# A change to a kernel

A Trainium2 kernel in Tile. Each change is traced through the code before it is run; then its result is given, and at the end why.

## The inputs

From the reference program:

~~~python
D_MODEL = 1024
BATCH = 1
SEQ = 1024
DEPTH = 1
DEC_BATCH = 8
DEC_SEQ = 4
PAST_LEN = 2048
PAGE_SIZE = 128
HEAD_DIM = 64
N_HEADS_ATTN = 8
N_HEADS_RWKV = 8
C_ATTN = N_HEADS_ATTN * HEAD_DIM
C_RWKV = N_HEADS_RWKV * HEAD_DIM
DILATIONS = ((128, 1), (512, 4), (2048, 16))
MAX_WINDOW = 2048
N_BUCKETS = 32
MAX_DISTANCE = 2048
LORA_DECAY = 32
LORA_ICLR = 32
LORA_GATE = 64
COLS_RWKV = 3 * C_RWKV + LORA_DECAY + LORA_ICLR + LORA_GATE
D_IN = 3 * C_ATTN + COLS_RWKV
PEER_HEADS = 8
PEER_KEYS = 128
PEER_EXPERTS = PEER_KEYS * PEER_KEYS
PEER_QDIM = 256
PEER_HALF = PEER_QDIM // 2
PEER_TOPK = 16
PEER_CHUNK = 256
NORM_EPS = 1e-6
GN_EPS = 64e-5
NEG_INF = -1e30
ATTN_SCALE = HEAD_DIM ** -0.5
kernel_name = 'hymba_dilated_rwkv7_peer_step'
~~~

The reference program's inputs, by name, type and shape:

~~~text
x_prompt: float32 [1, 1024, 1024]
x_sample: float32 [8, 4, 1024]
c_prompt: float32 [1, 1024]
c_sample: float32 [8, 1024]
cache_k_win: float32 [1, 8, 2048, 8, 64]
cache_v_win: float32 [1, 8, 2048, 8, 64]
state_wkv: float32 [1, 8, 8, 64, 64]
state_shift: float32 [1, 8, 1664]
ada_w: float32 [1, 1024, 6144]
ada_b: float32 [1, 6144]
norm1_g: float32 [1, 1024]
norm2_g: float32 [1, 1024]
w_in: float32 [1, 1024, 3200]
q_norm_g: float32 [1, 64]
k_norm_g: float32 [1, 64]
rel_bias: float32 [32, 8]
mu_shift: float32 [1, 1664]
w0: float32 [1, 512]
w_w2: float32 [1, 32, 512]
a0: float32 [1, 512]
w_a2: float32 [1, 32, 512]
w_g2: float32 [1, 64, 512]
k_k: float32 [1, 512]
k_a: float32 [1, 512]
r_k: float32 [1, 8, 64]
lnx_g: float32 [1, 512]
lnx_b: float32 [1, 512]
w_out: float32 [1, 1024, 1024]
w_peer_q: float32 [1, 1024, 2048]
peer_sub_keys: float32 [1, 8, 2, 128, 128]
expert_u: float32 [1, 16384, 1024]
expert_v: float32 [1, 16384, 1024]
~~~

## The kernel

This version passes the check below. Parts that the changes do not touch are left out, as marked.

~~~python
import itertools
import math
from contextlib import ExitStack
import numpy as np
import concourse.bass as bass
import concourse.tile as tile
from concourse import mybir
from concourse._compat import with_exitstack
FT = mybir.dt.float32
FR = mybir.dt.float32r
I32 = mybir.dt.int32
U32 = mybir.dt.uint32
AF = mybir.ActivationFunctionType
OP = mybir.AluOpType
AX = mybir.AxisListType
D = 1024
T = 1024
NS = 32
N = T + NS
NT = T // 128
KD = D // 128
H = 8
C = 64
WA = 512
CR = 1664
NCR = CR // 128
DIN = 3 * WA + CR
NQ = 2048
TOPK = 16
BIG = -1.0e30
FAR = 384
NEAR = 512
NKEY = FAR + NEAR
NKS = NKEY + NS
# ... lines 35 to 40 stand in the diff
    safe = np.maximum(d, 1) / 16
    large = 16 + (np.log(safe) / math.log(2048 / 16) * 16).astype(np.int64)
    return np.where(d < 16, d, np.minimum(large, 31))
def _mult(d):
    d = np.asarray(d)
    m = ((d >= 0) & (d <= 128)).astype(np.int64)
    m += (d >= 0) & (d <= 512) & (d % 4 == 0)
    m += (d >= 0) & (d <= 2048) & (d % 16 == 0)
    return m
def _shape_constants():
    f = np.float32
    i = np.arange(128)
    out = {}
    out["ident"] = np.eye(128, dtype=f)
    out["flip"] = np.eye(128, dtype=f)[::-1]
    same64 = (i[:, None] // 64) == (i[None, :] // 64)
    strict = (same64 & (i[:, None] < i[None, :])).astype(f)
    incl = (same64 & (i[:, None] <= i[None, :])).astype(f)
    out["mask_a"] = strict
    out["mask_r"] = incl
    same32 = (i[:, None] // 32) == (i[None, :] // 32)
    out["mask_o"] = (same64 & ~same32 & (i[:, None] < i[None, :])).astype(f)
    out["mask_bd"] = same64.astype(f)
    s4 = (i[:, None] // 4) == (i[None, :] // 4)
    out["bsel"] = np.stack([((2 * p + i[:, None] // 64) == np.arange(8)[None, :]) for p in range(4)], 1).reshape(128, 32).astype(f)
# ... lines 66 to 71 stand in the diff
    b = _bucket(np.maximum(d, 0))
    tab = np.zeros((33, 1152), f)
    tab[:32] = (b[None] == np.arange(32)[:, None]) & (m[None] > 0)
    tab[32] = np.where(m > 0, np.log(np.maximum(m, 1)), BIG)
    out["btab"] = tab
    pos = np.concatenate([(16 * np.arange(FAR // 4)[:, None] + np.arange(4)[None]).ravel(),
                          np.arange(2048 - NEAR, 2048)])
    oh = np.zeros((4, 32, NKS), f)
    lm = np.full((2, 4, 4, NKS), BIG, f)
    for s in range(4):
        d = 2048 + s - pos
        m = _mult(d)
        bb = _bucket(np.maximum(d, 0))
        oh[s, :, :NKEY] = (bb[None] == np.arange(32)[:, None]) & (m[None] > 0)
        lm[:, :, s, :NKEY] = np.where(m > 0, np.log(np.maximum(m, 1)), BIG)
        for b in range(8):
            for s2 in range(4):
                d = s - s2
                if d >= 0:
                    oh[s, _bucket(d), NKEY + 4 * b + s2] = 1.0
                    lm[b // 4, b % 4, s, NKEY + 4 * b + s2] = math.log(float(_mult(d)))
    out["soh"] = oh.reshape(128, NKS)
# ... lines 94 to 96 left out
PAR = {"mu": NCR, "a0": 4, "kk": 4, "ka": 4, "rk": 4, "lg": 4, "lb": 4, "n1": KD}
# ... lines 98 to 106 left out
def tile_hybrid_step(ctx, tc, ins, outs):
    nc = tc.nc
    A = ins
    ve, sc, gp, te, sy = nc.vector, nc.scalar, nc.gpsimd, nc.tensor, nc.sync
    def open_pool(es, name, side="left"):
        return es.enter_context(tc.tile_pool(name=name, bufs=1, side=side, reuse_waits="tile"))
    def open_psum(es, name, **tags):
        pool = es.enter_context(tc.tile_pool(name=name, bufs=1, space=bass.MemoryType.PSUM, reuse_waits="tile"))
        def bank(tag, n=512):
            return pool.tile([128, n], FT, tag=tag, name=tag, bufs=tags[tag])
        return bank
    const = open_pool(ctx, "const")
    dram = ctx.enter_context(tc.tile_pool(name="dram", bufs=1, space=bass.MemoryType.DRAM))
    def load(pool, name, shape=None, src=None):
        src = A["c_" + name] if src is None else src
        t = pool.tile(list(shape or src.shape), FT, name="c_" + name)
        sy.dma_start(t, src)
        return t
    def split(src, hi, lo):
        sc.copy(hi, src)
        ve.tensor_tensor(lo, src, hi.bitcast(FT), op=OP.subtract)
    def mm3(out, l, r, first, last):
        te.matmul(out, l[0], r[0], start=first, stop=False)
        te.matmul(out, l[0], r[1], start=False, stop=False)
        te.matmul(out, l[1], r[0], start=False, stop=last)
    ident = load(const, "ident")
    flip = load(const, "flip")
    def transpose_flipped(out, x):
        te.matmul(out, x, flip, start=True, stop=True)
# ... lines 136 to 145 left out
        ve.tensor_tensor(z, y, y, op=OP.mult)
        ve.scalar_tensor_tensor(z, v, -0.5, z, op0=OP.mult, op1=OP.mult)
        ve.scalar_tensor_tensor(y, z, 1.5, y, op0=OP.add, op1=OP.mult)
        return y
    par = load(const, "par", src=A["par"])
# ... lines 151 to 153 left out
    def weave(*streams):
        live = [[g, max(n, 1), 0] for g, n in streams]
        while live:
            s = min(live, key=lambda s: (s[2] + 0.5) / s[1])
            try:
                next(s[0])
                s[2] += 1
                yield
            except StopIteration:
                live.remove(s)
    def run(g):
        for _ in g:
            pass
    mod_d = dram.tile([9, 6 * D], FT, name="mod_d")
    qkv_d = [dram.tile([NT + 1, 128, WA], FT, name=f"{x}_d") for x in "qkv"]
    pb_d = dram.tile([NCR, 128, N + 1], FT, name="pb_d")
    mix_d = dram.tile([KD, 128, N], FT, name="mix_d")
    x1_d = dram.tile([NT + 1, 128, D], FT, name="x1_d")
    h2_d = dram.tile([NT + 1, 128, D], FT, name="h2_d")
    wq_d = dram.tile([16, 128, KD, 128], FT, name="wq_d")
    bias_d = dram.tile([H, 1152], FT, name="bias_d")
    eids = [const.tile([128, 128], I32, name=f"eid{i}") for i in range(NT + 1)]
    gates = [const.tile([128, 128], FT, name=f"gate{i}") for i in range(NT + 1)]
    def col0(i):
        return NS + 128 * i if i < NT else 0
    def rows(i):
        return 128 if i < NT else NS
    def mod_rows(pool, seg, i, tag, n, bufs=1):
        t = pool.tile([128, D], FT, tag=tag, name=tag, bufs=bufs)
        o = seg * D
        if i < NT:
            sy.dma_start(t, _ap(mod_d, o, [[0, 128], [1, D]]))
        else:
            for b in range(8):
                sy.dma_start(t[4 * b:4 * b + 4, :], _ap(mod_d, (1 + b) * 6 * D + o, [[0, 4], [1, D]]))
        return t
    ab1 = const.tile([128, 2, KD, 9], FT, name="ab1")
    lastc = const.tile([128, NCR, 9], FT, name="lastc")
    qmask = const.tile([128, 2], FT, name="qmask")
    mask_bd = load(const, "mask_bd")
    scT = const.tile([128, KD, 32], FT, name="scT")
    def ada_rows(pa, pp, r, bufs):
        ps = pp("ada")
        for k in range(KD):
            for g in range(4):
                w = pa.tile([128, 512], FT, tag="adaw", name="adaw", bufs=bufs)
                c0 = (4 * r + g) * 512
                gp.dma_start(w, A["ada_w"][k * 128:(k + 1) * 128, c0:c0 + 512])
                te.matmul(ps[32 * g:32 * g + 32, :], scT[:, k], w, start=(k == 0), stop=(k == KD - 1),
# ... lines 203 to 206 left out
        for g in range(4):
            c0 = (4 * r + g) * 512
            sy.dma_start(bias[32 * g:32 * g + 32, :], _ap(A["ada_b"], c0, [[0, 32], [1, 512]]))
        md = pa.tile([128, 512], FT, tag="md", name="md", bufs=2)
        ve.tensor_tensor(md, ps, bias, op=OP.add)
        for g in range(4):
            c0 = (4 * r + g) * 512
            sy.dma_start(mod_d[:, c0:c0 + 512], md[32 * g:32 * g + 9, :])
        if r == 0:
            pt = pp("ada")
            for j in range(4):
                te.transpose(pt[:, j * 128:(j + 1) * 128], md[:, j * 128:(j + 1) * 128], ident)
            v = pt.rearrange("p (j g b) -> p g j b", j=4, g=4)
            for g in range(2):
                sc.copy(ab1[:, 1, 4 * g:4 * g + 4, :], v[:, g, :, :9])
# ... lines 222 to 225 left out
    eh = ExitStack()
    hpb = open_pool(eh, "hpb")
    hT_b = [hpb.tile([128, KD, 512], FR, name=f"hTb{s}") for s in range(2)]
    ea = ExitStack()
    hpa = open_pool(ea, "hpa")
    hT_a = [hpa.tile([128, KD, cols_a], FR, name=f"hTa{s}") for s in range(2)]
    with ExitStack() as es:
        pa = open_pool(es, "norm1")
        pp = open_psum(es, "norm1p", ada=1, tr=4)
        cT = load(pa, "cT", src=A["cT"])
        gp.memset(scT, 0.0)
        sc.activation(scT[:, :, :9], cT, AF.Silu)
        x_all = pa.tile([128, NT + 1, D], FT, name="x_all")
        ss = pa.tile([128, NT + 1], FT, name="ss")
        ve.memset(ss, 1.0)
        for i in range(NT):
            sy.dma_start(x_all[:, i], A["x"][NS + 128 * i:NS + 128 * (i + 1), :])
        sy.dma_start(x_all[:NS, NT], A["x"][:NS, :])
        run(ada_rows(pa, pp, 0, 8))
        for i in range(NT + 1):
            n = rows(i)
            junk = pa.tile([128, D], FT, tag="junk", name="junk", bufs=1)
            sc.activation(junk[:n], x_all[:n, i], AF.Square, accum_out=ss[:n, i:i + 1])
        rstd = rsqrt(pa, ss, 1.0 / D, 1e-6, [128, NT + 1], "rstd")
        for i in range(NT + 1):
            n = rows(i)
            sc.activation(x_all[:n, i], x_all[:n, i], AF.Identity, scale=rstd[:n, i:i + 1])
        pt = pp("tr")
        for k in range(KD):
            te.transpose(pt[:, k * 32:(k + 1) * 32], x_all[:NS, NT, k * 128:(k + 1) * 128], ident[:NS, :NS])
        hs = pa.tile([128, KD, 8, 4], FT, name="hs")
        ve.tensor_tensor(hs, pt[:, :256].rearrange("p (k b s) -> p k b s", k=KD, b=8),
                         ab1[:, 0, :, 1:, None].to_broadcast([128, KD, 8, 4]), op=OP.mult)
        ve.tensor_tensor(hs, hs, ab1[:, 1, :, 1:, None].to_broadcast([128, KD, 8, 4]), op=OP.add)
        split(hs.rearrange("p k b s -> p k (b s)"), hT_a[0][:, :, :NS], hT_a[1][:, :, :NS])
        for hT, t4, c0 in ((hT_a, 0, NS), (hT_b, 1, 0)):
            for k in range(KD):
                pt = pp("tr")
                for j in range(4):
                    te.transpose(pt[:, j * 128:(j + 1) * 128], x_all[:, 4 * t4 + j, k * 128:(k + 1) * 128], ident)
                hf = pa.tile([128, 512], FT, tag="hf", name="hf", bufs=2)
                sc.activation(hf, pt, AF.Identity, scale=ab1[:, 0, k, 0:1], bias=ab1[:, 1, k, 0:1])
                split(hf, hT[0][:, k, c0:c0 + 512], hT[1][:, k, c0:c0 + 512])
    def project(pw, pp, hT, tiles, blocks):
        ssq = pw.tile([128, 5, H], FT, tag="ssq", name="ssq", bufs=2)
        kg = pw.tile([128, C], FT, name="kg")
        sy.dma_start(kg, _ap(A["k_norm_g"], 0, [[0, 128], [1, C]]))
        first = tiles[0][0] == NT
        def w_group(c0, n):
            w = pw.tile([128, KD, 256], FT, tag="w", name="w", bufs=1)
            sy.dma_start(w[:, :, :n], _ap(A["w_in"], c0, [[DIN, 128], [128 * DIN, KD], [1, n]]))
            wh = pw.tile([128, KD, 256], FR, tag="wh", name="wh", bufs=2)
            wl = pw.tile([128, KD, 256], FR, tag="wl", name="wl", bufs=2)
            split(w[:, :, :n], wh[:, :, :n], wl[:, :, :n])
            return wh, wl
        for cg in (6, 2, 3, 0, 1, 4, 5):
            nch = 2 if cg < 6 else 1
            wh, wl = w_group(3 * WA + cg * 256, nch * 128)
            for cc in range(nch):
                ch = 2 * cg + cc
                pb = pw.tile([128, cols_a], FT, tag="pb", name="pb", bufs=2)
                for c0, n in blocks:
                    ps = pp("pj")
                    for k in range(KD):
                        mm3(ps[:, :n], [t[:, k, cc * 128:(cc + 1) * 128] for t in (wh, wl)],
                            [t[:, k, c0:c0 + n] for t in hT], k == 0, k == KD - 1)
                        if k == 3:
                            yield
                    sc.copy(pb[:, c0:c0 + n], ps[:, :n])
                    yield
                if first:
                    sy.dma_start(pb_d[ch, :, :NS], pb[:, :NS])
                    sy.dma_start(pb_d[ch, :, NS + 1:NS + 513], pb[:, NS:])
                    ve.tensor_copy(lastc[:, ch, 1:9], pb[:, 3:NS:4])
                else:
                    sy.dma_start(pb_d[ch, :, NS + 513:], pb[:, :512])
                    ve.tensor_copy(lastc[:, ch, 0:1], pb[:, 511:512])
        for which in (1, 0, 2):
            row = pw.tile([128, 5, WA], FT, tag="row", name="row", bufs=1)
            if which < 2:
                ve.memset(ssq, 1.0)
            for half in range(2):
                wh, wl = w_group(which * WA + half * 256, 256)
                for ti, (i, c0) in enumerate(tiles):
                    n = rows(i)
                    ps = pp("pj")
                    for k in range(KD):
                        mm3(ps[:, :256], [t[:, k, c0:c0 + 128] for t in hT], [wh[:, k], wl[:, k]],
                            k == 0, k == KD - 1)
                    sc.copy(row[:n, ti, half * 256:half * 256 + 256], ps[:n, :256])
# ... lines 316 to 323 left out
            for ti, (i, c0) in enumerate(tiles):
                n = rows(i)
                v = row[:n, ti].rearrange("p (h c) -> p h c", h=H)
# ... lines 327 to 330 left out
                if which:
                    nm = "kv"[which - 1]
                    sy.dma_start(outs[nm + "_p"][128 * i:128 * (i + 1), :] if i < NT else outs[nm + "_s"], row[:n, ti])
                sy.dma_start(qkv_d[which][i, :n, :], row[:n, ti])
            yield
        if not first:
            shr = pw.tile([128, 5, WA], FT, tag="row", name="shr", bufs=1).rearrange("p a b -> p (a b)")[:9, :CR]
            for c4 in range(4):
                n = min(4, NCR - 4 * c4)
                pt = pp("pj")
                for j in range(n):
                    te.transpose(pt[:9, j * 128:(j + 1) * 128], lastc[:, 4 * c4 + j], ident)
                sc.copy(shr[:, c4 * 512:c4 * 512 + n * 128], pt[:9, :n * 128])
# ... lines 344 to 346 left out
    def delta_consts(rc):
        for x in ("mask_a", "mask_r", "mask_o", "bsel", "halves"):
            R[x] = load(rc, x)
        R["wlora"] = load(rc, "wlora", src=A["wlora"])
# ... lines 351 to 361 left out
        for t_ in R["S"] + R["BK"] + R["Vz"] + [R["BD"]]:
            gp.memset(t_, 0.0)
# ... lines 364 to 371 left out
    def log_decay(pool, pp, lt, c0, n):
        ps = pp("rw")
        te.matmul(ps[:n, :], lt[:, c0:c0 + n], R["wlora"][:, 0], start=True, stop=True)
# ... lines 375 to 380 left out
        ps = pp("rw")
# ... lines 382 to 386 left out
    def spread(pool, pp, rn, p, n, nj):
# ... lines 388 to 407 left out
        pt = pp("rw")
# ... lines 409 to 413 left out
        ve.tensor_tensor(o, o, bv, op=OP.add)
        ve.tensor_tensor(o, o, g, op=OP.mult)
# ... lines 416 to 418 left out
    def rwkv_prompt(pp, side, qs):
        n = 256
        for qi in qs:
            t0 = 256 * qi
            with ExitStack() as es:
# ... lines 424 to 552 left out
                for j in range(2):
# ... lines 554 to 556 left out
                    for gq in range(2):
                        hd = slice(4 * gq, 4 * gq + 4)
                        pr = (2 * gq, 2 * gq + 1)
# ... lines 560 to 601 left out
                        x1 = T2("xy", 1)
# ... lines 603 to 616 left out
                        pg = pp("rw")
# ... lines 618 to 684 left out
    def attn_prompt(pp, side, tiles):
        with ExitStack() as es:
# ... lines 687 to 691 left out
            def pair(p):
                ch = slice(p * 128, (p + 1) * 128)
# ... lines 694 to 734 left out
            def values(p, j, h):
                vr = live[p][0]
                i = tiles[j]
                st = live.pop((p, j, h))
                pT = pa.tile([128, nkt, 128], FT, tag="pT", name="pT", bufs=nb)
                for g in range(0, i + 1, 4):
                    m = min(4, i + 1 - g)
                    ps = pp("at")
                    for b in range(m):
                        transpose_flipped(ps[:, b * 128:(b + 1) * 128], st[:, (g + b) * 128:(g + b + 1) * 128])
                    dst = pT[:, g:g + m].rearrange("p a b -> p (a b)")
                    if (h + g // 4) % 2:
                        ve.tensor_copy(dst, ps[:, :m * 128])
                    else:
                        sc.copy(dst, ps[:, :m * 128])
                live[p, j, "p", h] = pT
            def finish(p, j):
                vr = live[p][0]
                i = tiles[j]
                rs = live.pop((p, j))
                pTs = [live.pop((p, j, "p", h)) for h in range(2)]
                po = pp("at")
                for b in range(i + 1):
                    for h in range(2):
                        te.matmul(po[64 * h:64 * h + 64, :128], vr[:, b, h * C:(h + 1) * C], pTs[h][:, b],
                                  start=(b == 0), stop=(b == i), skip_group_check=True)
                ve.reciprocal(rs, rs)
                rr = pa.tile([128, 2, C], FT, tag="rr", name="rr", bufs=2)
                ve.tensor_copy(rr, rs[:, :, None].to_broadcast([128, 2, C]))
                transpose_flipped(po[:, 128:256], rr.rearrange("p a b -> p (a b)"))
                om = pa.tile([128, 2, 128], FT, tag="om", name="om", bufs=2)
                sc.copy(om[:, 0], po[:, :128])
                ve.tensor_tensor(om[:, 1], om[:, 0], po[:, 128:256], op=OP.mult)
                sy.dma_start(mix_d[p, :, col0(i):col0(i) + 128], om[:, 1])
# ... lines 769 to 783 left out
    def attn_sample(pp, side):
        with ExitStack() as es:
# ... lines 786 to 816 left out
            for g in range(2):
# ... lines 818 to 887 left out
                te.transpose(pt[:, :128], o2, ident)
                oT = pa.tile([128, 4, H, 4], FT, tag="soT", name="soT", bufs=2)
                sc.copy(oT.rearrange("p b h s -> p (b h s)"), pt[:, :128])
# ... lines 891 to 897 left out
    samp_d = dram.tile([8, 6, H, 4, C], FT, name="samp_d")
    ys_d = dram.tile([NS, WA], FT, name="ys_d")
    def rwkv_sample(pp, side):
        n = NS
        with ExitStack() as es:
            pm = open_pool(es, "rws", side)
            pv = pm.tile([128, NCR, 8, 4], FT, name="pv")
            raw = pm.tile([128, NCR, NS], FT, name="raws")
            shT = load(pm, "shT", src=A["shT"])
# ... lines 907 to 911 left out
            ve.tensor_tensor(xs, xs, raw, op=OP.subtract)
# ... lines 913 to 924 left out
            for p in range(4):
                psl = slice(p * 128, (p + 1) * 128)
                xk, r, v_ = xs[:, 4 + p], xs[:, p], xs[:, 8 + p]
                pn = spread(pm, pp, rn, p, n, 1)
# ... lines 929 to 937 left out
                sc.copy(g[:, p], ps[:, :n])
# ... lines 939 to 949 left out
                for j, x in enumerate((kk, kka, k2, r)):
                    te.transpose(pt[:n, j * 128:(j + 1) * 128], x, ident)
                sc.copy(tok[:, 1:5, psl], pt[:n].rearrange("p (a b) -> p a b", a=4))
                pt = pp("rw")
                te.transpose(pt[:n, :128], v_, ident)
                sc.copy(tok[:, 5, psl], pt[:n, :128])
# ... lines 956 to 960 left out
            sy.dma_start(st.rearrange("p a b -> p (a b)"), A["state"])
# ... lines 962 to 998 left out
    def project_out(pp, tiles, h2T, hcol):
        nt = len(tiles)
        c_lo = min(col0(i) for i in tiles)
        L = {}
        with ExitStack() as es:
            px = open_pool(es, "x1")
            x1s = [px.tile([128, D], FT, name=f"x1_{j}") for j in range(nt)]
            with ExitStack() as e2:
                pa = open_pool(e2, "wo")
                mh = [pa.tile([128, KD, 128 * nt], FR, name=f"mh{s}") for s in range(2)]
                for j, i in enumerate(tiles):
                    n = rows(i)
                    m = pa.tile([128, KD, 256], FT, tag="wr", name="mr", bufs=1)[:, :, :128]
                    c0 = col0(i) if i < NT else 0
                    sy.dma_start(m, mix_d[:, :, c0:c0 + 128].rearrange("k p t -> p k t"))
                    split(m, *(t[:, :, j * 128:(j + 1) * 128] for t in mh))
                    sy.dma_start(x1s[j][:n], A["x"][NS + 128 * i:NS + 128 * i + 128, :] if i < NT else A["x"][:NS, :])
                    yield
                for cq in range(4):
                    s_ = slice(256 * cq, 256 * cq + 256)
                    w = pa.tile([128, KD, 256], FT, tag="wr", name="wr", bufs=1)
                    sy.dma_start(w, _ap(A["w_out"], 256 * cq, [[D, 128], [128 * D, KD], [1, 256]]))
                    wo = [pa.tile([128, KD, 256], FR, tag=f"wo{s}", name=f"wo{s}", bufs=1) for s in range(2)]
                    split(w, *wo)
                    for j, i in enumerate(tiles):
                        n = rows(i)
                        ps = pp("mm")
                        for k in range(KD):
                            mm3(ps[:, :256], [m[:, k, j * 128:(j + 1) * 128] for m in mh], [w_[:, k] for w_ in wo],
                                k == 0, k == KD - 1)
                        g1 = pa.tile([128, 256], FT, tag="g1s" if i == NT else "g1", name="g1", bufs=1)
                        if i == NT:
                            for b in range(8):
                                sy.dma_start(g1[4 * b:4 * b + 4, :],
                                             _ap(mod_d, (1 + b) * 6 * D + 2 * D + 256 * cq, [[0, 4], [1, 256]]))
                        elif j == 0 or tiles[j - 1] == NT:
                            sy.dma_start(g1, _ap(mod_d, 2 * D + 256 * cq, [[0, 128], [1, 256]]))
                            L["g1"] = g1
                        if i < NT:
# ... lines 1038 to 1042 left out
            pa = open_pool(es, "norm2")
            n2 = pa.tile([128, D], FT, name="n2")
            sy.dma_start(n2, _ap(A["norm2_g"], 0, [[0, 128], [1, D]]))
            ss = pa.tile([128, nt], FT, name="ss2")
            ve.memset(ss, 1.0)
            for j, i in enumerate(tiles):
                n = rows(i)
                t = pa.tile([128, D], FT, tag="t", name="t2", bufs=2)
                sc.activation(t[:n], x1s[j][:n], AF.Square, accum_out=ss[:n, j:j + 1])
                sy.dma_start(x1_d[i, :n, :], x1s[j][:n])
            rs = rsqrt(pa, ss, 1.0 / D, 1e-6, [128, nt], "n2r")
            yield
            for j, i in enumerate(tiles):
                n = rows(i)
                if j == 0 or tiles[j - 1] == NT:
                    sh2, sc2 = (mod_rows(pa, sgm, i, tg, n) for sgm, tg in ((3, "sh2"), (4, "sc2")))
                    ve.scalar_tensor_tensor(sc2[:n], sc2[:n], 1.0, n2[:n], op0=OP.add, op1=OP.mult)
                t = pa.tile([128, D], FT, tag="t", name="t2", bufs=2)
# ... lines 1061 to 1063 left out
                for q in range(2):
                    pt = pp("mm")
                    for k in range(4):
                        te.transpose(pt[:, k * 128:k * 128 + n], t[:n, (4 * q + k) * 128:(4 * q + k + 1) * 128],
                                     ident[:n, :n])
                    pv = pt.rearrange("p (k t) -> p k t", k=4)[:, :, :n]
                    c0 = hcol[i]
                    sc.copy(h2T[0][:, 4 * q:4 * q + 4, c0:c0 + n], pv)
                    ve.tensor_tensor(h2T[1][:, 4 * q:4 * q + 4, c0:c0 + n], pv,
                                     h2T[0][:, 4 * q:4 * q + 4, c0:c0 + n].bitcast(FT), op=OP.subtract)
                yield
    def fold_keys(pa, pp):
        for hp_ in range(16):
            sk = pa.tile([128, 128], FT, tag="sk", name="sk", bufs=2)
            sy.dma_start(sk, A["skT"][:, hp_])
            w = pa.tile([128, D], FT, tag="wpT", name="wpT", bufs=2)
            sy.dma_start(w, A["wpT"][hp_])
            st = pa.tile([128, KD, 128], FT, tag="wst", name="wst", bufs=2)
            for q in range(2):
# ... lines 1083 to 1086 left out
                sc.copy(st[:, 4 * q:4 * q + 4], ps.rearrange("p (k t) -> p k t", k=4))
            sy.dma_start(wq_d[hp_], st)
            yield
    def route_scores(pp, h2T, tiles, hcol, vs, ius):
        with ExitStack() as es:
            pa = open_pool(es, "route")
            for g in range(8):
                w = pa.tile([128, KD, 256], FT, tag="w", name="w", bufs=1)
                for a in range(2):
                    sy.dma_start(w[:, :, a * 128:(a + 1) * 128], wq_d[2 * g + a])
                wh = pa.tile([128, KD, 256], FR, tag="wh", name="wh", bufs=2)
                wl = pa.tile([128, KD, 256], FR, tag="wl", name="wl", bufs=2)
                split(w, wh, wl)
                for j, i in enumerate(tiles):
                    n = rows(i)
                    ps = pp("mm")
                    c0 = hcol[i]
                    for k in range(KD):
                        mm3(ps[:, :256], [t[:, k, c0:c0 + 128] for t in h2T], [wh[:, k], wl[:, k]],
                            k == 0, k == KD - 1)
                    for a in range(2):
                        x = 2 * g + a
                        s = ps[:n, a * 128:(a + 1) * 128]
                        v, iu = vs[i], ius[i]
                        r = pa.tile([128, 128], FT, tag="tr", name="tr", bufs=2)
                        ve.max(v[:n, x, :8], s)
                        ve.max_index(iu[:n, x, :8], v[:n, x, :8], s)
                        ve.match_replace(r[:n], v[:n, x, :8], s, -3.0e38)
                        ve.max(v[:n, x, 8:], r[:n])
                        ve.max_index(iu[:n, x, 8:], v[:n, x, 8:], r[:n])
                    yield
    def open_picks(es, tiles):
        pa = open_pool(es, "pick")
        iota50 = load(pa, "iota50")
        vs = {i: pa.tile([128, 16, TOPK], FT, name=f"tv{i}") for i in tiles}
        ius = {i: pa.tile([128, 16, TOPK], U32, name=f"ti{i}") for i in tiles}
        return pa, iota50, vs, ius
    def route_pick(picks, i):
        pa, iota50, vs, ius = picks
        n = rows(i)
        v, eid, gate = vs[i], eids[i], gates[i]
# ... lines 1128 to 1141 left out
        top = pa.tile([128, H, TOPK], FT, tag="tt", name="tt", bufs=1)
# ... lines 1143 to 1153 left out
        ef = pa.tile([128, H, TOPK], FT, tag="te", name="te", bufs=1)
        for h in range(H):
            eq = pa.tile([128, TOPK, NCAND], FT, tag="tq", name="tq", bufs=1)
            sh = [n, TOPK, NCAND]
            ve.tensor_tensor(eq[:n], pf[:n, h, :, None].to_broadcast(sh), iota50[:n, None, :].to_broadcast(sh),
                             op=OP.is_equal)
            ve.tensor_tensor(eq[:n], eq[:n], cid[:n, h, None, :].to_broadcast(sh), op=OP.mult)
            ve.tensor_reduce(ef[:n, h], eq[:n], axis=AX.X, op=OP.add)
            if h % 4 == 3:
                yield
        ve.tensor_copy(eid[:n], ef[:n].rearrange("p h k -> p (h k)"))
        gs = pa.tile([128, H], FT, tag="th", name="th", bufs=1)
        gv = gate[:n].rearrange("p (h k) -> p h k", h=H)
        ve.tensor_tensor(gv, top[:n], top[:n, :, :1].to_broadcast([n, H, TOPK]), op=OP.subtract)
        sc.activation(gate[:n], gate[:n], AF.Exp)
        ve.tensor_reduce(gs[:n], gv, axis=AX.X, op=OP.add)
        ve.reciprocal(gs[:n], gs[:n])
        ve.tensor_tensor(gv, gv, gs[:n, :, None].to_broadcast([n, H, TOPK]), op=OP.mult)
        yield
    def gathered(gat, table, idx):
        t = gat.tile([128, D], FT, tag="row", name="row", bufs=NROW)
        gp.indirect_dma_start(out=t, out_offset=None, in_=table,
                              in_offset=bass.IndirectOffsetOnAxis(ap=idx, axis=0))
        return t
    def expert_dots(gat, pg, eid, gate, h2, npick):
# ... lines 1179 to 1184 stand in the diff
                                    accum_out=co[:, j:j + 1])
# ... lines 1186 to 1226 stand in the diff
                for x in range(8):
                    s, g = 2 * s2 + x // 4, x % 4
                    q = 32 * g + s
                    t = gathered(gat, A["expert_v"], eT[:, q:q + 1])
                    for hf in range(2):
                        te.matmul(acc[32 * g:32 * g + 32, 512 * hf:512 * hf + 512], z[:, x, 31 - s:63 - s],
                                  t[:, 512 * hf:512 * hf + 512], start=(s == 0), stop=(s == 31), skip_group_check=True)
# ... lines 1234 to 1240 stand in the diff
        for q in range(4):
            ps_ = slice(32 * q, 32 * q + 32)
# ... lines 1243 to 1266 stand in the diff
        pm = open_pool(es, "ada", "right")
        pp = open_psum(es, "proj_ap", pj=2, ada=1)
        z = pw.tile([128, NCR], FT, name="zero1")
        ve.memset(z, 0.0)
        sy.dma_start(_ap(pb_d, NS, [[N + 1, 128], [128 * (N + 1), NCR], [1, 1]]), z[:, :, None])
        ada = itertools.chain(ada_rows(pm, pp, 1, 8), ada_rows(pm, pp, 2, 8))
        run(weave((project(pw, pp, hT_a, [(NT, 0)] + [(i, col0(i)) for i in tiles_a], ((0, 272), (272, 272))), 85), (ada, 10)))
    ea.close()
    er = ExitStack()
    rc = open_pool(er, "rconst", "right")
    delta_consts(rc)
    attn_bias()
    with ExitStack() as ep:
        pr = open_psum(ep, "rwp", rw=4, py=1)
        rw = rwkv_prompt(pr, "right", (0, 1))
        with ExitStack() as es:
            pw = open_pool(es, "proj_b")
            pp = open_psum(es, "proj_bp", pj=2)
            run(weave((project(pw, pp, hT_b, [(i, 128 * (i - 4)) for i in tiles_b], ((0, 512),)), 53),
                      (itertools.islice(rw, 55), 55)))
        eh.close()
        with ExitStack() as es:
            pf = open_pool(es, "fold")
            pp = open_psum(es, "attnp", at=2, fk=1)
# ... lines 1291 to 1296 stand in the diff
    ek = ExitStack()
    picks = open_picks(ek, tiles_a)
    with ExitStack() as es:
        pp = open_psum(es, "outap", mm=3)
        h2p = open_pool(es, "h2a")
        h2T = [h2p.tile([128, KD, 512], FR, name=f"h2Ta{s}") for s in range(2)]
        hcol = {i: 128 * i for i in tiles_a}
        run(project_out(pp, tiles_a, h2T, hcol))
# ... lines 1305 to 1314 stand in the diff
        at = attn_prompt(pp, "right", tiles_b)
# ... lines 1316 to 1338 stand in the diff
    a = {}
    a["x"] = np.concatenate([g["x_sample"].reshape(NS, D), g["x_prompt"][0]], 0)
    c = np.concatenate([g["c_prompt"], g["c_sample"]], 0)
    a["cT"] = np.ascontiguousarray(c.T.reshape(KD, 128, 9).transpose(1, 0, 2))
    a["ada_w"] = g["ada_w"][0]
    a["ada_b"] = g["ada_b"]
    a["w_in"] = g["w_in"][0]
    a["k_norm_g"] = g["k_norm_g"]
    cols = lambda v: v.reshape(-1, 128).T
    par = {"mu": g["mu_shift"][0], "a0": g["a0"][0], "kk": g["k_k"][0], "ka": g["k_a"][0],
           "rk": g["r_k"][0].reshape(-1), "lg": g["lnx_g"][0], "lb": g["lnx_b"][0], "n1": g["norm1_g"][0]}
    a["par"] = np.concatenate([cols(par[k]) for k in PAR], 1)
    a["q_norm_g"] = g["q_norm_g"]
    a["norm2_g"] = g["norm2_g"]
    a["w_out"] = g["w_out"][0]
# ... lines 1354 to 1359 stand in the diff
    wl[32, 0] = g["w0"][0]
    wl[32:64, 1] = g["w_a2"][0]
    wl[64:, 2] = g["w_g2"][0]
    a["wlora"] = wl
    a["shT"] = g["state_shift"][0].reshape(8, NCR, 128).transpose(2, 1, 0)
    a["state"] = g["state_wkv"][0].reshape(8, H, 2, 2048).transpose(2, 0, 1, 3).reshape(128, 2048)
    a["rel_bias"] = g["rel_bias"]
    pos = np.concatenate([(16 * np.arange(FAR // 4)[:, None] + np.arange(4)[None]).ravel(),
                          np.arange(2048 - NEAR, 2048)])
    a["kc"] = g["cache_k_win"][0][:, pos].reshape(8, NKEY, 4, 128).transpose(0, 3, 2, 1)
    a["vc"] = g["cache_v_win"][0][:, pos].reshape(8, NKEY, WA)
    for k, v in CONSTS.items():
        a["c_" + k] = v
    return {k: np.ascontiguousarray(v) for k, v in a.items()}
_OUTS = {
    "k_p": (T, WA), "v_p": (T, WA), "k_s": (NS, WA), "v_s": (NS, WA), "sh_p": (1, CR), "sh_s": (8, CR),
    "wkv_p": (H, C, C), "wkv_s": (128, 2048),
    "y_p": (T, D), "y_s": (NS, D),
}
def kernel(**inputs):
    from concourse import bacc
    from concourse.bass_utils import run_bass_kernel_spmd
    arrays = _layout(inputs)
    nc = bacc.Bacc("TRN2", target_bir_lowering=False, num_devices=1)
    ia = {n: nc.dram_tensor("in_" + n, a.shape, mybir.dt.from_np(a.dtype), kind="ExternalInput").ap()
# ... lines 1385 to 1389 left out
    o = {n: np.asarray(r.results[0]["out_" + n]) for n in _OUTS}
    ws = o["wkv_s"].reshape(2, 8, H, 32, C).transpose(1, 2, 0, 3, 4).reshape(1, 8, H, C, C)
    return (o["y_p"].reshape(1, T, D), o["y_s"].reshape(8, 4, D),
            o["k_p"].reshape(1, 1, T, H, C), o["v_p"].reshape(1, 1, T, H, C),
            o["wkv_p"].reshape(1, 1, H, C, C), o["sh_p"].reshape(1, 1, CR),
            o["k_s"].reshape(1, 8, 4, H, C), o["v_s"].reshape(1, 8, 4, H, C),
            np.ascontiguousarray(ws), o["sh_s"].reshape(1, 8, CR))
~~~

## The check

Each version is built for the chip and then run in the instruction-level simulator with its race detector on. The run must end, and the outputs must be finite and agree with the reference within bounds. A version can fail by a data race, a semaphore race, a deadlock, NaN or inf, wrong values, a read of memory that it has not written, or a refusal by the build. The simulator fills memory that was never written with NaN and refuses most reads of bytes that still belong to an earlier tile. Tile gives a tile its slot at its first write; tiles of one tag take their slots in the order in which the code first writes them, while other ready work may be reordered; a deadlock over slots is found when the kernel is built. The race detector takes semaphore waits and drains, with what follows from them, as order. Queue order serves between TensorE's matmuls and transposes, except in the row-tile case below; on another engine it does not order a compute instruction's write after an earlier compute instruction's read, whatever the distance. It also counts as data races, when nothing orders them, two engines on one PSUM bank and 32-partition quadrant, reads included; two matmuls from different row tiles of one tiling mode into one bank and quadrant; and two Pool instructions in which different Q7 cores both read or both write the same 16 partitions, the cores being counted from each operand's start partition. A wait on an engine's compute instruction covers its earlier compute instructions. Most reads of SBUF or PSUM bytes last written under another tensor's name are refused, padding included.

## Change 1, to the kernel above

~~~diff
--- before.py
+++ after.py
@@ -35,6 +35,7 @@
 RECTS = ((0, 1, 16), (1, 1, 8), (2, 1, 5), (3, 1, 4), (4, 1, 3), (5, 3, 2), (8, 8, 1))
 NROW = 6
 VPE = (1, 1, 1, 1, 1, 1, 1, 1)
+POOL_LO = ()
 NCAND = sum(a * b for _, a, b in RECTS)
 def _bucket(d):
     d = np.asarray(d, dtype=np.int64)
@@ -66,6 +67,7 @@
     out["hm"] = np.repeat((((i[:, None] // 4) % 8) == np.arange(8)[None, :])[:, :, None], 1, 2).reshape(128, 8).astype(f)
     out["halves"] = np.stack([i < 64, i >= 64], 1).astype(f)
     out["iota50"] = np.repeat(np.arange(NCAND, dtype=f)[None], 128, 0)
+    out["iota128"] = np.repeat(np.arange(128, dtype=f)[None], 128, 0)
     out["qsel"] = np.tile(np.eye(32, dtype=f), (4, 1))
     d = 1023 - np.arange(1152)
     m = _mult(d)
@@ -1179,6 +1181,7 @@
         hp2 = pg("gh", D)
         sc.copy(hp2, h2)
         co = gat.tile([128, 128], FT, tag="co", name="co", bufs=2)
+        dots[eid.tensor.name] = co
         for j in range(npick):
             t = gathered(gat, A["expert_u"], eid[:, j:j + 1])
             ve.tensor_tensor_reduce(out=t, in0=t, in1=hp2, scale=1.0, scalar=0.0, op0=OP.mult, op1=OP.add,
@@ -1186,41 +1189,46 @@
             yield
         sc.activation(co[:, :npick], co[:, :npick], AF.Gelu)
         ve.tensor_tensor(co[:, :npick], co[:, :npick], gate[:, :npick], op=OP.mult)
-        yield co
-    def finish(pool, acc, i, n, src=None):
-        x1 = pool.tile([128, D], FT, tag="row", name="fx", bufs=NROW)
+    dots = {}
+    def finish(pool, acc, i, n, tags=("row", "row"), bufs=NROW):
+        x1 = pool.tile([128, D], FT, tag=tags[0], name="fx", bufs=bufs)
         sy.dma_start(x1[:n], x1_d[i, :n, :])
-        g2 = mod_rows(pool, 5, i, "row", n, NROW)
+        g2 = mod_rows(pool, 5, i, tags[1], n, bufs)
         ve.tensor_tensor(g2[:n], acc[:n], g2[:n], op=OP.mult)
         ve.tensor_tensor(x1[:n], x1[:n], g2[:n], op=OP.add)
         if i < NT:
             sy.dma_start(outs["y_p"][128 * i:128 * (i + 1), :], x1)
         else:
             sy.dma_start(outs["y_s"], x1[:n])
-    def gather_tile(gat, pg, i, eid, gate, Z):
+    def gather_u(gat, pg, i):
         h2 = gat.tile([128, D], FT, tag="h2", name="h2", bufs=1)
         sy.dma_start(h2, h2_d[i])
-        for co in expert_dots(gat, pg, eid, gate, h2, 128):
+        yield from expert_dots(gat, pg, eids[i], gates[i], h2, 128)
+    def sum_rows(gat, acc, co, eid, npick):
+        for j in range(npick):
+            t = gathered(gat, A["expert_v"], eid[:, j:j + 1])
+            if j == 0:
+                ve.tensor_scalar(acc, t, co[:, 0:1], None, op0=OP.mult)
+            else:
+                ve.scalar_tensor_tensor(acc, t, co[:, j:j + 1], acc, op0=OP.mult, op1=OP.add)
             yield
-        acc = pg("gh", D)
+    def gather_v(gat, acc_bank, i, Z):
+        eid = eids[i]
+        co = dots[eid.tensor.name]
         if Z is None:
-            for j in range(128):
-                t = gathered(gat, A["expert_v"], eid[:, j:j + 1])
-                if j == 0:
-                    ve.tensor_scalar(acc, t, co[:, 0:1], None, op0=OP.mult)
-                else:
-                    ve.scalar_tensor_tensor(acc, t, co[:, j:j + 1], acc, op0=OP.mult, op1=OP.add)
-                yield
+            acc = acc_bank()
+            yield from sum_rows(gat, acc, co, eid, 128)
         else:
             ef = gat.tile([128, 128], FT, tag="ef", name="ef", bufs=1)
             ve.tensor_copy(ef, eid)
-            pt = pg("gh", D)
+            pt = acc_bank()
             te.transpose(pt[:, :128], ef, ident)
             te.transpose(pt[:, 128:256], co, ident)
             eT = gat.tile([128, 128], I32, tag="eT", name="eT", bufs=1)
             ve.tensor_copy(eT, pt[:, :128])
             cT = gat.tile([128, 32, 4], FT, tag="cT", name="cT", bufs=1)
             ve.tensor_copy(cT, pt[:, 128:256].rearrange("p (g s) -> p s g", g=4))
+            acc = acc_bank()
             for s2 in range(16):
                 z = Z[s2 % 2]
                 ve.tensor_copy(z[:, :, 31], cT[:, 2 * s2:2 * s2 + 2].rearrange("p s g -> p (s g)"))
@@ -1234,7 +1242,8 @@
                     yield
         finish(gat, acc, i, 128)
         yield
-    def gather_sample(gat, pg, eid, gate):
+    def gather_sample(gat, pg, acc_bank):
+        eid, gate = eids[NT], gates[NT]
         h2 = gat.tile([128, D], FT, tag="h2", name="h2", bufs=1)
         e4 = gat.tile([128, 32], I32, tag="e4", name="e4", bufs=1)
         g4 = gat.tile([128, 32], FT, tag="g4", name="g4", bufs=1)
@@ -1243,24 +1252,108 @@
             sy.dma_start(h2[ps_], h2_d[NT, :NS, :])
             sy.dma_start(e4[ps_], eid[:NS, ps_])
             sy.dma_start(g4[ps_], gate[:NS, ps_])
-        for co in expert_dots(gat, pg, e4, g4, h2, 32):
-            yield
-        acc = pg("gh", D)
-        for j in range(32):
-            t = gathered(gat, A["expert_v"], e4[:, j:j + 1])
-            if j == 0:
-                ve.tensor_scalar(acc, t, co[:, 0:1], None, op0=OP.mult)
-            else:
-                ve.scalar_tensor_tensor(acc, t, co[:, j:j + 1], acc, op0=OP.mult, op1=OP.add)
-            yield
+        yield from expert_dots(gat, pg, e4, g4, h2, 32)
+        acc = acc_bank()
+        yield from sum_rows(gat, acc, dots[e4.tensor.name], e4, 32)
         part = gat.tile([128, D], FT, tag="row", name="part", bufs=NROW)
         sc.copy(part, acc)
         qsel = load(gat, "qsel")
-        tot = pg("gh", D)
+        tot = acc_bank()
         for hf in range(2):
             te.matmul(tot[:NS, 512 * hf:512 * hf + 512], qsel, part[:, 512 * hf:512 * hf + 512], start=True, stop=True)
         finish(gat, tot, NT, NS)
         yield
+    NDENSE = 512
+    g_d = dram.tile([128, 128, NDENSE], FT, name="g_d")
+    def spread_gates(pa, pp, i, c0):
+        eid, gate = eids[i], gates[i]
+        keys = pa.tile([128, 2, 128], I32, tag="keys", name="keys", bufs=1)
+        ve.tensor_scalar(keys[:, 0], eid, 7, None, op0=OP.arith_shift_right)
+        ve.tensor_scalar(keys[:, 1], eid, 127, None, op0=OP.bitwise_and)
+        kf = pa.tile([128, 2, 128], FT, tag="kf", name="kf", bufs=1)
+        ve.tensor_copy(kf, keys)
+        pt = pp("gb")
+        for x, src in enumerate((kf[:, 0], kf[:, 1], gate)):
+            te.transpose(pt[:, x * 128:(x + 1) * 128], src, ident)
+        tr = pa.tile([128, 3, 128], FT, tag="tr3", name="tr3", bufs=2)
+        sc.copy(tr, pt[:, :384].rearrange("p (x t) -> p x t", x=3))
+        stage = pa.tile([128, 128, 128], FT, tag="stage", name="stage", bufs=1)
+        for t4 in range(32):
+            ps = pp("gb")
+            for j in range(4):
+                t = 4 * t4 + j
+                a = pa.tile([128, 128], FT, tag="oha", name="oha", bufs=4)
+                b = pa.tile([128, 128], FT, tag="ohb", name="ohb", bufs=4)
+                ve.tensor_scalar(a, iota128, tr[:, 0, t:t + 1], tr[:, 2, t:t + 1], op0=OP.is_equal, op1=OP.mult)
+                ve.tensor_scalar(b, iota128, tr[:, 1, t:t + 1], None, op0=OP.is_equal)
+                te.matmul(ps[:, j * 128:(j + 1) * 128], b, a, start=True, stop=True)
+            sc.copy(stage[:, :, 4 * t4:4 * t4 + 4], ps.rearrange("p (t i) -> p i t", t=4))
+            yield
+        sy.dma_start(g_d[:, :, c0:c0 + 128].rearrange("i p t -> p i t"), stage)
+        yield
+    def split2(src, hi, lo, j):
+        sc.copy(hi, src)
+        (gp if j in POOL_LO else ve).tensor_tensor(lo, src, hi.bitcast(FT), op=OP.subtract)
+    def dense(pa, pp, h2T, c0, tiles):
+        nt = len(tiles)
+        n = 128 * nt
+        NG = 4
+        acc = pa.tile([128, nt, 2, 512], FT, name="dacc")
+        C_, V_ = {}, {}
+        def hidden(b):
+            u = pa.tile([128, KD, 128], FT, tag="u", name="u", bufs=2)
+            sy.dma_start(u, A["uT"][b])
+            uh = pa.tile([128, KD, 128], FR, tag="uh", name="uh", bufs=2)
+            ul = pa.tile([128, KD, 128], FR, tag="ul", name="ul", bufs=2)
+            split2(u, uh, ul, 4 * (b % 2))
+            g = pa.tile([128, n], FT, tag="g", name="g", bufs=2)
+            sy.dma_start(g, g_d[b])
+            ps = pp("ds", n)
+            for k in range(KD):
+                mm3(ps, (uh[:, k], ul[:, k]), [t[:, k, c0:c0 + n] for t in h2T], k == 0, k == KD - 1)
+            t = pa.tile([128, n], FT, tag="act", name="act", bufs=2)
+            sc.activation(t, ps, AF.Gelu)
+            ve.tensor_tensor(t, t, g, op=OP.mult)
+            ch = pa.tile([128, n], FR, tag="ch", name="ch", bufs=2 * NG)
+            cl = pa.tile([128, n], FR, tag="cl", name="cl", bufs=2 * NG)
+            split(t, ch, cl)
+            C_[b] = (ch, cl)
+        def values(grp, dh):
+            for b in range(NG * grp, NG * grp + NG):
+                v = pa.tile([128, 512], FT, tag="v", name="v", bufs=2)
+                sy.dma_start(v, A["expert_v"][128 * b:128 * b + 128, 512 * dh:512 * dh + 512])
+                vh = pa.tile([128, 512], FR, tag="vh", name="vh", bufs=6)
+                vl = pa.tile([128, 512], FR, tag="vl", name="vl", bufs=6)
+                split2(v, vh, vl, b % 4)
+                V_[b, dh] = (vh, vl)
+        def output(grp, dh, tt):
+            ps = pp("do")
+            for x in range(NG):
+                b = NG * grp + x
+                mm3(ps, [c[:, 128 * tt:128 * tt + 128] for c in C_[b]], V_[b, dh], x == 0, x == NG - 1)
+            if grp == 0:
+                ve.tensor_copy(acc[:, tt, dh], ps)
+            else:
+                ve.tensor_tensor(acc[:, tt, dh], acc[:, tt, dh], ps, op=OP.add)
+        ngrp = 128 // NG
+        for grp in range(-1, ngrp):
+            todo = []
+            if grp >= 0:
+                values(grp, 0)
+                todo = [(dh, tt) for dh in range(2) for tt in range(nt)]
+            per = (len(todo) + NG - 1) // NG
+            for x in range(NG):
+                if grp + 1 < ngrp:
+                    hidden(NG * (grp + 1) + x)
+                    yield
+                for dh, tt in todo[x * per:(x + 1) * per]:
+                    if (dh, tt) == (1, 0):
+                        values(grp, 1)
+                    output(grp, dh, tt)
+                    yield
+        for j, i in enumerate(tiles):
+            finish(pa, acc[:, j].rearrange("p a b -> p (a b)"), i, 128, ("fx", "fg"), 1)
+            yield
     tiles_a, tiles_b = [0, 1, 2, 3], [4, 5, 6, 7]
     with ExitStack() as es:
         pw = open_pool(es, "proj_a")
@@ -1291,6 +1384,7 @@
             run(weave((rw, 65), (itertools.chain(weave((attn_prompt(pp, "left", tiles_a), 90), (fold_keys(pf, pp), 16)),
                                                  attn_sample(pp, "left")), 130)))
     gat = open_pool(ctx, "gat")
+    iota128 = load(gat, "iota128")
     Z = [gat.tile([128, 8, 63], FT, name=f"Z{j}") for j in range(2)]
     for z in Z:
         gp.memset(z, 0.0)
@@ -1305,10 +1399,12 @@
         run(route_scores(pp, h2T, tiles_a, hcol, picks[2], picks[3]))
     run(route_pick(picks, 0))
     pg = open_psum(ctx, "gatp", gh=1)
-    def gather(tiles):
-        for i in tiles:
-            yield from gather_tile(gat, pg, i, eids[i], gates[i], Z if VPE[i] else None)
-    ga = gather(tiles_a)
+    bank_g = lambda: pg("gh", D)
+    def gather_early():
+        for i in tiles_a[:2]:
+            yield from gather_u(gat, pg, i)
+            yield from gather_v(gat, bank_g, i, Z if VPE[i] else None)
+    ga = gather_early()
     with ExitStack() as ep:
         pr = open_psum(ep, "rwp2", rw=3, py=1)
         pp = open_psum(ep, "attnp2", at=2)
@@ -1316,23 +1412,34 @@
         run(weave((itertools.islice(ga, 130), 130), (itertools.chain(*(route_pick(picks, i) for i in tiles_a[1:])), 12),
                   (itertools.islice(at, 30), 30)))
         ek.close()
-        run(weave((itertools.islice(ga, 300), 300), (rwkv_prompt(pr, "left", (2, 3)), 120),
+        run(weave((itertools.islice(ga, 200), 200), (rwkv_prompt(pr, "left", (2, 3)), 120),
                   (itertools.chain(at, rwkv_sample(pr, "right")), 90)))
     er.close()
+    h2p = open_pool(ctx, "h2b")
+    h2T = [h2p.tile([128, KD, 544], FR, name=f"h2Tb{s}") for s in range(2)]
+    hcol = {i: NS + 128 * (i - 4) for i in tiles_b}
+    hcol[NT] = 0
     with ExitStack() as es:
-        pp = open_psum(es, "outbp", mm=3)
+        pp = open_psum(es, "outbp", mm=3, gb=2)
         tb = [NT] + tiles_b
         picks = open_picks(es, tb)
-        h2p = open_pool(es, "h2b")
-        h2T = [h2p.tile([128, KD, 544], FR, name=f"h2Tb{s}") for s in range(2)]
-        hcol = {i: NS + 128 * (i - 4) for i in tiles_b}
-        hcol[NT] = 0
-        run(weave((itertools.islice(ga, 300), 300),
-                  (itertools.chain(project_out(pp, tb, h2T, hcol), route_scores(pp, h2T, tb, hcol, picks[2], picks[3]),
-                                   *(route_pick(picks, i) for i in tiles_b + [NT])), 31 + 40 + 20)))
-    run(ga)
-    run(gather(tiles_b))
-    run(gather_sample(gat, pg, eids[NT], gates[NT]))
+        def route_b():
+            yield from project_out(pp, tb, h2T, hcol)
+            yield from route_scores(pp, h2T, tb, hcol, picks[2], picks[3])
+            with ExitStack() as e2:
+                pa = open_pool(e2, "spread")
+                for i in tiles_b:
+                    yield from weave((route_pick(picks, i), 4), (spread_gates(pa, pp, i - 1, 128 * (i - 5)), 33)) if i > 4 else route_pick(picks, i)
+                yield from weave((route_pick(picks, NT), 4), (spread_gates(pa, pp, 7, 384), 33))
+        run(weave((ga, 200), (route_b(), 31 + 40 + 20 + 130)))
+    pd = open_psum(ctx, "densep", ga=1, ds=2, do=2)
+    bank_a = lambda: pd("ga", D)
+    def gather_late():
+        yield from gather_u(gat, pg, 2)
+        yield from weave((gather_v(gat, bank_a, 2, Z if VPE[2] else None), 129), (gather_u(gat, pg, 3), 129))
+        yield from weave((gather_v(gat, bank_a, 3, Z if VPE[3] else None), 129), (gather_sample(gat, pg, bank_a), 129))
+    pa = open_pool(ctx, "dense")
+    run(weave((gather_late(), 128 * 4 + 64), (dense(pa, pd, h2T, NS, tiles_b), 390)))
 def _layout(i):
     f = np.float32
     g = {k: np.asarray(v) for k, v in i.items()}
@@ -1354,6 +1461,7 @@
     a["wpT"] = g["w_peer_q"][0].reshape(D, 16, 128).transpose(1, 2, 0)
     a["skT"] = g["peer_sub_keys"][0].reshape(16, 128, 128).transpose(2, 0, 1)
     a["expert_u"] = g["expert_u"][0]
+    a["uT"] = g["expert_u"][0].reshape(128, 128, KD, 128).transpose(0, 3, 2, 1)
     a["expert_v"] = g["expert_v"][0]
     wl = np.zeros((128, 3, WA), f)
     wl[:32, 0] = g["w_w2"][0]
~~~

### Trace

1. The diff in order.
- `POOL_LO = ()`: `split2` always picks `ve`.
- `iota128`: a new [128,128] fp32 constant, later loaded into `gat`.
- `expert_dots`: stores `co` in `dots` (tag `co`, bufs 2) in place of the last `yield co`.
- `finish`: takes tags and bufs as parameters.
- `gather_tile` is split into `gather_u` (PSUM tag `gh`), `gather_v` (bank function passed in) and `sum_rows`.
- `gather_sample` takes `pg` and `acc_bank`.
- `spread_gates`: pool `spread`, PSUM `gb`, DRAM `g_d`.
- `dense`: PSUM `ds`, `do`; SBUF tags u, uh, ul, g, act, ch, cl, v, vh, vl, fx, fg.
- Driver: `gather_early` for tiles 0 and 1; `h2b` moves to `ctx`; `outbp` gets `gb=2`; `densep` is `ga=1, ds=2, do=2`; `gather_late` is woven with `dense`.
- `_layout`: `uT`.

2. PSUM banks. `pg("gh", D)` is 1024 fp32, 4 KiB, two banks. With `rwp2` (3+1) and `attnp2` (2) that makes 8. With `outbp`, 3+2+2 = 7. With `densep`, `ga` takes 2, `ds` 2, `do` 2, plus `gh` 2, again 8. The Trainium skill's page on PSUM gives 8 banks per partition, so it fits.

3. SBUF at the dense stage. `dense`: dacc 16 KiB, u 8, uh and ul 16, g 4, act 4, ch and cl 8×2×2 = 32, v 4, vh and vl 6×2×2 = 24, fx and fg 8, together 116. `gat`: rows 24, Z 4, h2 4, small tags about 4. `h2b`: 8×544×4×2 = 34. `const`: eids and gates 9, plus about 4 visible. The sum is about 199 KiB against about 208. Nothing printed exceeds the limit. The spread stage: stage 64 plus about 9, picks about 22, then 36, 34 and 13, about 178 KiB.

4. `spread_gates`. `keys` is written by both shift and mask before `kf` reads it. `tr` is written over all 384 columns. Operands `tr[:, 0, t:t+1]` and `tr[:, 2, t:t+1]` are both fp32, so they share a dtype, as two pointer scalars must. Experts are 128·i + j: `a` is one-hot in the high key times gate and `b` one-hot in the low key, so `b.T @ a` gives [low, high], copied to `stage[p=low, i=high, t]`. `g_d[i, p, t]` then matches the chunk `uT[b]`, whose last axis is the expert within block b. `uT` is (block, d within k, k, expert), which matches `h2T[k]`. Tiles: i = 5, 6, 7 spread tiles 4, 5, 6 at columns 0, 128, 256; the final call spreads 7 at 384. All four `g_d` column ranges are written before `dense` reads.

5. `dense` slots. Can ch/cl run out? Group grp+1 is produced while grp is consumed: 4+4 = 8 slots, bufs 8. Group grp+2's first write comes after group grp's last output, since `todo` is 8 entries, per = 2, all issued in the four x trips. vh: `values(grp, 0)` takes 4 of 6; `values(grp, 1)` takes four more when (1,0) is reached, after the last output with dh=0, so all earlier readers are already issued. No cycle there.

6. Early gathers. In `gather_early`, `gh` holds hp2, then pt, then acc, in strict sequence for each tile: hp2's last reader precedes pt, and pt's readers `eT` and `cT` precede `acc = acc_bank()`. Weaving with `route_b` shares none of these tags. It closes.

7. `gather_late`, first weave: `gather_v(gat, bank_a, 2)` with `gather_u(gat, pg, 3)`. Banks are `ga` against `gh`. `co` has two slots: tile 2's and tile 3's. Row slots are shared, but each row's reader depends only on its own bank, already held. It advances.

8. Second weave: `gather_v(gat, bank_a, 3, Z)` with `gather_sample(gat, pg, bank_a)`. Both receive `bank_a`, which is `pd("ga", D)` with `ga=1`. Are the two uses apart in time? Both have weight 129, so the weave alternates, `gather_v` first.
- `gather_v` trip 1 writes pt, copies it out, calls `acc = acc_bank()` and issues the matmuls of pick 1 into acc. The loop yields once per x: 128 trips, s from 0 to 31. `finish` reads acc in trip 129.
- `gather_sample` uses `gh` for 32 trips. In its trip 33 it calls `acc = acc_bank()` again, and `sum_rows` issues `ve.tensor_scalar(acc, t, co[:, 0:1], ...)`, the first write of a second `ga` tile.
- At that moment `gather_v` has issued 33 of 128 picks. Its acc is still written in trips 34 to 128 and read in 129.

9. Can the second `ga` tile get its slot? Only after the first acc is released, and the release depends on all of its accessors, trips 34 to 129 included. Could those simply be scheduled ahead of the blocked vector write? Ready work may be reordered, but each needs a row of tag `row`, bufs `NROW` = 6, first written in code order: A34, S1, A35, S2, A36, and so on, S0 having come just before A34. S0 is read by the blocked `tensor_scalar`, S1 onward by `scalar_tensor_tensor` on the same blocked acc. None of those slots is given back. The A rows come and go through the rest until S0 to S5 fill all six slots. The next A row, around pick 39 to 40 of 128, has no slot, so its matmuls cannot issue, acc of tile 3 is never finished, and `ga` never becomes free. The cycle is closed: `ga` waits on a row slot, row slots wait on `ga`.

10. Does a later place save it? The sample side has 65 trips and ends near `gather_v` trip 65, still inside the accumulation, so no order of the weave separates them. `dense` weaving around it changes only other tags. `tot = acc_bank()` comes after `part` is copied out, but behind the same block.

11. Weighing. Space is the rival, with about 9 KiB of apparent room at the dense stage. Indices, layout and gate spreading trace correctly. The slot cycle over `ga` (one buffer) and `row` (six) follows from code order on every schedule. The forecast is a deadlock found while the kernel is being built, before any simulated values.

Verdict before the run: it deadlocks (chance of passing: 4 in 100).

### Result

The version deadlocked.

~~~text
DeadlockException: Deadlock detected!
Tile ga_31808 (needed by I-31813, InstTensorScalarPtr from kernel.py::1211) is waiting for a slot of tag 'ga' (without tag= or offset=, a tile's tag is its name) of pool 'densep' (bufs=1); all of that tag's slots are held by ga_30226.
Tile row_32043 (needed by I-32046, InstDMACopy from kernel.py::1177) is waiting for a slot of tag 'row' (without tag= or offset=, a tile's tag is its name) of pool 'gat' (bufs=6); all of that tag's slots are held by row_31809, row_31834, row_31899, row_31924, row_31949, row_32038.
If the tiles on a line above must be live at the same time, raise bufs= for their tag or give some of them another tag.
  line 1495, in kernel: with tile.TileContext(nc) as tc:
~~~

## Trying a fix

Steps 8 and 9 found it: ga_31808, first written by `ve.tensor_scalar` in `sum_rows`, waits for ga_30226; row_32043 waits behind six held `row` tiles. The repair must give `gather_sample` another bank; `bank_g` is free of `gather_v` there and already open.

~~~diff
--- before.py
+++ after.py
@@ -1438,5 +1438,5 @@
         yield from gather_u(gat, pg, 2)
         yield from weave((gather_v(gat, bank_a, 2, Z if VPE[2] else None), 129), (gather_u(gat, pg, 3), 129))
-        yield from weave((gather_v(gat, bank_a, 3, Z if VPE[3] else None), 129), (gather_sample(gat, pg, bank_a), 129))
+        yield from weave((gather_v(gat, bank_a, 3, Z if VPE[3] else None), 129), (gather_sample(gat, pg, bank_g), 129))
     pa = open_pool(ctx, "dense")
     run(weave((gather_late(), 128 * 4 + 64), (dense(pa, pd, h2T, NS, tiles_b), 390)))
~~~

Tile 3 keeps `ga`, while the sample's `hp2`, `acc` and `tot` follow one another in `gh`. The readers of each come before the next one's first write, so every row is released without the other stream. PSUM stays at eight banks and no SBUF is added. `co` has a slot left by tile 2. What remains is a fault in the dense path that the deadlock hid; nothing printed points to one. Chance of passing: 88 in 100.

The patched version passed the check.

The run confirms the forecast: the patched version passes with the weave and its overlap kept. It was not run on a chip. The patch cures the slot cycle and gives up only the sample's separate banks. "The repair must give `gather_sample` another bank" is too strong: running the two streams one after the other would also break the cycle, at the cost of that overlap. The other weave inside `gather_late` keeps its two streams on different bank tags, `ga` and `gh`.

## Why change 1 failed

The rule that decides the case comes from the check's text and the message: a tile waits at its first write until its tag has a free slot, and tiles of one tag take slots in the order in which the code writes them. A slot is free only when all uses of the tile in it are done.

Before the change the accumulators, `hp2` and `tot` all shared `gh`, but `gather_sample` ran alone, after every tile, so no stream asked for the tag while another still held it.

On a chip. The build stops while the instructions are being ordered, so no program exists and nothing reaches a chip.

The trace in hindsight. The forecast was right. Steps 8 and 9 decided it: one `ga` slot asked for twice, then six `row` slots filled by sample rows. Recounted, 33 picks are issued before the second `acc`. S1 to S5 alternate with A34 to A38, so A39 is the row without a slot, within step 9's "around pick 39 to 40". The sample stream has 32 + 32 + 1 = 65 trips, as step 10 says.

The patched version, which differs from the failing one only in one bank function, passed. That settles for this check the doubts over space, PSUM banks, gate spreading, `dense` slots and the first weave.

To carry over. When a change weaves two streams that ran one after the other, list every tag both draw from, including those reached through a passed-in bank function. For a tag whose slots one stream holds across many trips, check whether the other stream asks for one in that span. If it does, check whether the holder needs, in order to finish, a slot of any other tag that the blocked stream can fill.
